# A change to a kernel

A Trainium2 kernel in raw Bass. Each change is traced through the code before it is run; then its result is given, and at the end why.

## The inputs

From the reference program:

~~~python
D_MODEL = 1024
BATCH = 1
SEQ = 1024
DEPTH = 1
CTX_LEN = 256
GRID_W = 64
MIX_WIDTH = D_MODEL
HY_WIDTH = MIX_WIDTH // 2
HG_WIDTH = MIX_WIDTH - HY_WIDTH
HG_HEADS = 4
HG_HEAD_DIM = HG_WIDTH // HG_HEADS
HY_ORDER = 2
HY_SHORT = 3
HY_BANDS = 16
HY_POS_DIM = 2 * HY_BANDS + 1
HY_FILTER_HIDDEN = 64
HY_DECAY_TARGET = 1e-2
HY_FAST_DECAY = 0.3
HY_SLOW_DECAY = 1.5
HY_WINDOW_SHIFT = 0.05
CHUNK = 64
N_EXPERTS = 16
CAPACITY_FACTOR = 2
EXPERT_FF = 2 * D_MODEL
IN_COLS = 3 * HY_WIDTH + 5 * HG_WIDTH
EPS = 1e-6
DEPTH_2 = 2
MIX_W = D_MODEL
FOURIER_W = MIX_W // 4
FOURIER_GROUPS = 4
FOURIER_GD = FOURIER_W // FOURIER_GROUPS
POOL_W = MIX_W // 4
POOL_WINDOWS = (2, 4, 8, 16)
POOL_GD = POOL_W // len(POOL_WINDOWS)
ATTN_W = MIX_W - FOURIER_W - POOL_W
QK_DIM = 64
V_DIM = 2 * QK_DIM
N_HEADS = ATTN_W // V_DIM
QK_W = N_HEADS * 2 * QK_DIM
Q_BLOCK = 128
ROPE_THETA = 10000.0
A_OFF = 0
B_OFF = A_OFF + FOURIER_W
Q_OFF = B_OFF + POOL_W
K_OFF = Q_OFF + QK_W
def setup_inputs(seed=0):
    out = dict(first_inputs(seed))
    for name, value in second_inputs(seed + 1).items():
        if name != "x":
            out[name + "_2"] = value
    return out
def setup_inputs(seed=0):
    import zlib
    import numpy as np
    out = dict(_drawn_inputs(seed))
    spreads = {}
    factors = {'ctx': 8.0,
     'c_ctx': 8.0,
     'hy_conv_b': 5.138,
     'hy_pos_b1': 3.801,
     'hy_freq1': 8.0,
     'hy_pos_b2': 3.218,
     'hy_freq2': 8.0,
     'hy_norm_g': 5.101,
     'hg_lb': 5.534,
     'hg_norm_g': 7.145,
     'norm2_g': 4.88,
     'ctx_2': 2.706,
     'norm_g_2': 4.217,
     'qk_norm_g_2': 8.0,
     'lam_vecs_2': 8.0,
     'subln_g_2': 7.177}
    for name, (base, spread) in spreads.items():
        noise = np.random.default_rng([zlib.crc32(name.encode()), seed]).standard_normal(out[name].shape)
        drawn = base * np.exp(spread * noise) if base else spread * noise
        out[name] = jnp.asarray(drawn.astype(out[name].dtype))
    for name, factor in factors.items():
        out[name] = (out[name] * factor).astype(out[name].dtype)
    return out
~~~

## The kernel

This version passes the check below. Parts that the changes do not touch are left out, as marked.

~~~python
import math
from contextlib import ExitStack, contextmanager
import concourse.bass as bass
import numpy as np
from concourse import mybir
F32 = mybir.dt.float32
F32R = mybir.dt.float32r
BF16 = mybir.dt.bfloat16
U32 = mybir.dt.uint32
ALU = mybir.AluOpType
ACT = mybir.ActivationFunctionType
AX = mybir.AxisListType.X
P = 128
D = 1024
KD = D // P
SEQ = 1024
NT = SEQ // P
CTX = 256
NC_ = CTX // P
TOK = SEQ + CTX
BANK = 512
GRID = 64
EPS = 1e-6
HY = 512
HG_HEADS = 4
LEVELS = 7
HFF = 64
POS = 33
E = 16
# ... lines 30 to 38 left out
QK = 64
class Chain:
    def __init__(self, sem):
        self.sem, self.n = sem, 0
# ... lines 43 to 47 left out
    def __init__(self, sem):
        self.sem, self.base = sem, 0
    def at(self, k):
        return self.base + 16 * k
    def close(self, k):
        self.base += 16 * k
class Core:
    def __init__(self, nc, io, tap):
        self.nc, self.io, self.tap = nc, io, tap
        self.stack = ExitStack()
        self.zeroed_sems, self.used_sems, self.retired_sems, self.n_stage_sems = [], [], [], 0
        self.dve = Chain(self.sem("dve_step_done"))
        self.act = Chain(self.sem("act_step_done"))
        self.pool = Chain(self.sem("pool_step_done"))
        self.load = [Lane(self.sem(f"load_done_{i}")) for i in range(12)]
        self.store = [Lane(self.sem(f"store_done_{i}")) for i in range(8)]
        self.hstore = [Lane(self.sem(f"store_done_hw_{i}")) for i in range(8)]
    def sem(self, name):
        return self.stack.enter_context(self.nc.semaphore(name))
# ... lines 67 to 72 left out
    def __init__(self, core, name):
        self.core, self.nc, self.name = core, core.nc, name
        self.stack = ExitStack()
# ... lines 76 to 79 left out
    def sb(self, name, shape, dt=F32):
        return self.stack.enter_context(self.nc.sbuf_tensor(f"{self.name}_{name}", shape, dt))
# ... lines 82 to 84 left out
    def sem(self, name):
        core = self.core
        s = core.zeroed_sems.pop() if core.zeroed_sems else core.sem(f"stage_{core.n_stage_sems}_{self.name}_{name}")
        core.n_stage_sems += 1
        core.used_sems.append(s)
        return s
# ... lines 91 to 94 left out
        core = self.core
        mine, core.used_sems = core.used_sems, []
# ... lines 97 to 105 left out
VEC_A = [("c", 8), ("c_ctx", 8), ("c_2", 8), ("c_ctx_2", 8), ("norm1_g", 8), ("norm2_g", 8),
# ... lines 107 to 110 left out
    def __init__(self, st, name, shape):
        self.high, self.low = st.sb(name + "_high", shape, F32R), st.sb(name + "_low", shape, F32R)
# ... lines 113 to 119 left out
    at, n = {}, 0
    for name, k in vec:
        at[name] = n
        n += k
    return at, n
AT_A, N_A = offsets(VEC_A)
# ... lines 126 to 130 left out
def stage_mods(core, ahead_w, ahead_x):
    nc, io = core.nc, core.io
    groups = [("ada_w", 0, g) for g in range(12)]
    RING, RP, RR = 3, 2, 4
# ... lines 135 to 138 left out
        raw = [st.sb(f"raw{i}", [P, KD, BANK]) for i in range(RING)]
# ... lines 140 to 145 left out
        lin, turns, wave = (st.sb(k, [HFF, SEQ]) for k in ("lin", "turns", "wave"))
# ... lines 147 to 151 left out
        biases, turned = st.sem("biases"), st.sem("turned")
# ... lines 153 to 155 left out
        for dst, vec, width in ((rows_a, VEC_A, P), (rows_b, VEC_B, P), (rows_c, VEC_C, HFF)):
# ... lines 157 to 320 left out
LATE = [(l, g) for l in range(2) for g in range(6)]
# ... lines 322 to 330 left out
class LateMods:
    RING, ROWS, N = 3, 4, len(LATE)
    def __init__(self, core, st):
        self.core, self.nc = core, core.nc
        self.raw = [st.sb(f"raw{i}", [P, KD, BANK]) for i in range(self.RING)]
        self.rows = [st.sb(f"rows{i}", [2, BANK]) for i in range(self.ROWS)]
        self.bank = st.banks(2)
        self.done, self.copied = (core.sem(f"late_{k}") for k in ("product", "rows_copied"))
        self.lane, self.kept = core.load[9:9 + self.RING], core.hstore[0:self.ROWS]
# ... lines 340 to 365 left out
    def close(self):
        for r in range(self.RING):
            self.lane[r].close(len(range(r, self.N - LATE_EARLY, self.RING)))
        for r in range(self.ROWS):
            self.kept[r].close(len(range(r, self.N - LATE_EARLY, self.ROWS)))
def stage_front(core, name, segs, order, groups, rope=None, space=None, late=None, given=None, follow=False, mod=None,
                ahead=None, filter_inputs=None):
    nc, io = core.nc, core.io
    tiles = [None] * (NT + NC_)
    for src, sc, sh, t0 in segs:
# ... lines 376 to 380 left out
    N, G = len(jobs), len(groups)
# ... lines 382 to 389 left out
    R = len(turned_of)
# ... lines 391 to 397 left out
    RX, RS, NB, KP = 4, 6, 4, 4
    with Stage(core, name) as st:
# ... lines 400 to 422 left out
        (rms_done, xn_done, turned, out_a, out_v, split, done, copied_a, copied_v, high, low, w_free) = (
            st.sem(k) for k in ("rms", "xn", "turned", "out_a", "out_v", "split", "product", "copied_a", "copied_v",
                                "high", "low", "w_free"))
# ... lines 426 to 467 left out
        with st.block() as block:
# ... lines 469 to 581 left out
            def _(act):
# ... lines 583 to 634 left out
                def place(c):
                    if c >= 2:
                        act.wait_ge(core.hstore[RS + c % 2].sem, core.hstore[RS + c % 2].at(stores_of(c % 2, c)))
                    for v in range(units[c + 1] - units[c]):
                        u = units[c] + v
                        act.wait_ge(rturned, u + 1)
                        src = bank[4 + u % 4][:, :].rearrange("p (h t) -> p h t", t=P)
                        if v < 2:
                            nc.scalar.activation(staged[c % 2][0][:, 4 * v:4 * v + 4, :], src, ACT.Copy).then_inc(rplaced, 1)
                        else:
                            nc.scalar.activation(staged[c % 2][1][0:QK, 0:HM:2, :], src[0:QK, :, :], ACT.Copy)
                            nc.scalar.activation(staged[c % 2][1][QK:P, 1:HM:2, :], src[QK:P, :, :], ACT.Copy).then_inc(rplaced, 1)
# ... lines 647 to 685 left out
            def _(pe):
# ... lines 687 to 697 left out
                def turn_heads(c):
                    pe.wait_ge(parted, c + 1)
                    for v in range(units[c + 1] - units[c]):
# ... lines 701 to 703 left out
                        for j in range(4):
                            if v < 2:
                                src = both[c % 2][:, (4 * v + j) * P:(4 * v + j + 1) * P]
                            else:
                                src = x[3][:, (c % 2) * BANK + j * P:(c % 2) * BANK + (j + 1) * P]
# ... lines 709 to 746 left out
            def _(dve):
# ... lines 748 to 755 left out
                def normalise(t):
                    dve.wait_ge(rms_done, t + 1)
                    step(nc.vector.reciprocal(rstd[:, t:t + 1], rms[:, t:t + 1]))
                    src = x2[t % 2] if rescaled_tile(t) else x[t % RX][:, :]
# ... lines 760 to 857 left out
        for j in range(2 if R else 0):
            core.hstore[RS + j].close(stores_of(j, R))
# ... lines 860 to 865 stand in the diff
    RS = 6
    with Stage(core, name) as st:
        st.sb("inputs", [P, KD * BANK + 4 * D])
        win, wave, w_in, skip = core.filter_in
# ... lines 870 to 874 left out
        fold = [[st.sb(f"sum{o}", [P, NT, HY]), st.sb(f"dif{o}", [P, NT, HY])] for o in range(2)]
# ... lines 876 to 881 left out
        bank = st.banks(8)
        windows, tables, high, split, wfold, whigh, wsplit, taps, windowed, summed, normed, gains, spec, scaled, \
# ... lines 884 to 889 stand in the diff
            @block.sync
            def _(sp):
                sp.dma_start(lag0[:, :], io["t_lag0"]).then_inc(windows, 16)
# ... lines 893 to 898 stand in the diff
                        row = (f + m * HF) * P
                        sp.dma_start(core.spectra[o, s, row:row + P, :], out[n % RS][:, :]
# ... lines 901 to 904 left out
            def _(pe):
                def tap(o, j):
                    u = o * NT + j
                    if u >= 2:
                        pe.wait_ge(windowed, u - 1)
# ... lines 910 to 950 left out
            def _(act):
                act.wait_ge(core.load[8].sem, core.load[8].at(2))
                nc.scalar.activation(wave_high[HFF:P, :], wave[HFF:P, :], ACT.Copy).then_inc(high, 1)
                nc.scalar.activation(hs[0:HFF, :], wave[0:HFF, :], ACT.Copy).then_inc(high, 1)
# ... lines 955 to 957 left out
                for u in range(2 * NT):
                    o, j = divmod(u, NT)
                    act.wait_ge(windowed, u + 1)
# ... lines 961 to 963 left out
                    nc.scalar.activation(whole[u % 2][:, 1, :], fold[o][1][:, j, :], ACT.Abs).then_inc(absd, 1)
            @block.gpsimd
            def _(pool):
                core.pool(pool, nc.gpsimd.memset(ones[:, :], 1.0))
                nc.gpsimd.memset(w_low[HFF:P, :, :, :].bitcast(F32), 0.0).then_inc(ones_set, 1)
                for i, (o, f, s) in enumerate(pairs):
                    pool.wait_ge(scaled, 2 * (i + 1))
                    for m in range(2):
                        n = 2 * i + m
                        if n >= RS:
                            pool.wait_ge(core.hstore[n % RS].sem, core.hstore[n % RS].at(n // RS))
# ... lines 975 to 980 stand in the diff
                def fold_weights(o):
                    nc.vector.tensor_tensor(w_fold[:, o, 0, :], w_in[o][:, 0, :], w_in[o][:, 1, :], ALU.add)
                    nc.vector.tensor_tensor(w_fold[:, o, 1, :], w_in[o][:, 0, :], w_in[o][:, 1, :], ALU.subtract).then_inc(wfold, 1)
                def split_weights(o):
                    dve.wait_ge(whigh, o + 1)
                    nc.vector.tensor_tensor(w_low[0:HFF, o, :, :], w_fold[0:HFF, o, :, :], w_high[0:HFF, o, :, :].bitcast(F32),
                                            ALU.subtract).then_inc(wsplit, 1)
                def window(o, j):
# ... lines 989 to 998 left out
                    nc.vector.tensor_tensor(fold[o][1][:, j, :], b, win[:, j, :], ALU.mult).then_inc(windowed, 1)
                def size(o, j):
# ... lines 1001 to 1003 left out
                    to = a if j else acc[o][:, :]
# ... lines 1005 to 1017 left out
                def scale(i):
# ... lines 1019 to 1021 left out
                    for odd in range(2):
                        dve.wait_ge(spec, 2 * i + odd + 1)
                        to = eo[odd][i % 2][:, :]
# ... lines 1025 to 1032 left out
                nc.vector.tensor_tensor(hs[HFF:P, :], wave[HFF:P, :], wave_high[HFF:P, :].bitcast(F32), ALU.subtract).then_inc(split, 1)
# ... lines 1034 to 1051 left out
                window(1, NT - 1)
                size(1, NT - 1)
# ... lines 1054 to 1061 stand in the diff
        core.load[11].close(1)
# ... lines 1063 to 1114 stand in the diff
                        nc.gpsimd.tensor_tensor(pq[0][:, f, :], prod[0][:, :], prod[1][:, :], ALU.add)
                        nc.gpsimd.tensor_tensor(pq[1][:, f, :], prod[2][:, :], prod[3][:, :],
                                                ALU.subtract).then_inc(filtered, 1)
            @block.scalar
            def _(act):
                for o in range(2):
                    for c in range(CH):
                        for s in range(2):
                            n = 2 * (o * CH + c) + s
                            act.wait_ge(turned, n + 1)
# ... lines 1125 to 1131 left out
                    for f in range(NT):
                        n = o * NT + f + RSP
                        if n < 2 * NT:
                            act.wait_ge(multiplied, n - RSP + 1)
                            act.dma_start(spec[n % RSP][:, :, :],
                                          core.spectra[n // NT, :, (n % NT) * P:(n % NT + 1) * P, :].rearrange("s p c -> p s c")
                                          ).then_inc(core.load[4 + n % RSP].sem, 16)
                    for c in range(CH):
# ... lines 1140 to 1146 stand in the diff
                            core.act(act, nc.scalar.activation(mix[CH + c][:, :], mix[2 * CH + c][:, :], ACT.Square))
                            nc.scalar.activation(mix[c][:, :], mix[2 * CH + c][:, :], ACT.Copy,
                                                 scale=core.col_a[:, AT_A["hy_norm_g"] + c:AT_A["hy_norm_g"] + c + 1]
                                                 ).then_inc(squared, 1)
                            act.wait_ge(squared, c + 1)
                            act.dma_start(core.mix_t[c * P:(c + 1) * P, :], mix[c][:, :]).then_inc(core.hstore[c].sem, 16)
# ... lines 1153 to 1155 left out
                for c in range(CH):
                    act.wait_ge(core.hstore[c].sem, core.hstore[c].at(1))
            @block.tensor
            def _(pe):
# ... lines 1160 to 1166 stand in the diff
                            for j in range(4):
                                last = nc.tensor.transpose(bank[s][:, j * P:(j + 1) * P],
# ... lines 1169 to 1183 stand in the diff
                        last.then_inc(spectrum, 1)
                    pe.wait_ge(filtered, NT * (o + 1))
                    pe.wait_ge(table, 64)
                    for c in range(CH):
                        n = o * CH + c
# ... lines 1189 to 1195 stand in the diff
                                k = s if even else 1 - s
                                last = nc.tensor.matmul(bank[2 + 2 * (n % 3) + s][:, :],
                                                        pq[k][:, f, c * P:(c + 1) * P], inv[k][:, f, :],
                                                        start=(i == 0), stop=(i == NT - 1))
                        last.then_inc(back, 1)
                pe.wait_ge(squared, CH)
                pe.wait_ge(ones_set, 1)
                for t in range(NT):
                    for c in range(CH):
                        last = nc.tensor.matmul(bank[0][:, t:t + 1], mix[CH + c][:, t * P:(t + 1) * P], ones[:, :],
                                                start=(c == 0), stop=(c == CH - 1))
                last.then_inc(ssq, 1)
# ... lines 1208 to 1227 stand in the diff
                        n = o * NT + f
                        dve.wait_ge(spectrum, n + 1)
                        dve.wait_ge(core.load[4 + n % RSP].sem, core.load[4 + n % RSP].at(n // RSP + 1))
# ... lines 1231 to 1233 left out
                        c_, d_ = spec[n % RSP][:, 0, :], spec[n % RSP][:, 1, :]
                        nc.vector.tensor_tensor(prod[0][:, :], p, c_, ALU.mult)
                        nc.vector.tensor_tensor(prod[1][:, :], q, d_, ALU.mult)
# ... lines 1237 to 1244 stand in the diff
                        dve.wait_ge(b_copied, n + 1)
                        step(nc.vector.tensor_tensor(sm[:, :], a, bsb[:, :], ALU.add))
                        step(nc.vector.tensor_tensor(df[:, :], a, bsb[:, :], ALU.subtract))
                        x = mix[(o + 1) * CH + c]
# ... lines 1249 to 1255 stand in the diff
                            dve.wait_ge(y_done, c + 1)
# ... lines 1257 to 1263 stand in the diff
            core.hstore[j].close(1)
def stage_hgrn(core, name="hgrn"):
    nc, io = core.nc, core.io
    H, TL = HG_HEADS, NT + NC_
    ORDER = [[NT + c for c in range(NC_)] + list(range(NT)), [NT + c for c in reversed(range(NC_))] + list(reversed(range(NT)))]
# ... lines 1269 to 1276 left out
    with Stage(core, name) as st:
# ... lines 1278 to 1289 left out
        S = [[st.sb(f"s{d}{i}", [P, NT, P]) for d in range(2)] for i in range(2)]
        s0 = st.sb("s0", [P, P])
        R = [st.sb(f"r{i}", [P, NP, UT, P]) for i in range(2)]
# ... lines 1293 to 1304 left out
        spare = R[1][:, :, :, :].rearrange("p j t c -> p j (t c)")
# ... lines 1306 to 1766 left out
def stage_mix_norm(core, raw, yo, hT, logits, name="mixout"):
    nc, io = core.nc, core.io
    H = HG_HEADS
    WP = 4
    RY, RX = 3, 4
# ... lines 1772 to 1788 left out
        hyena, gain, rooted, silu, gated, turned, placed, done, added, w_high, w_low, y_high, y_low = (
            st.sem(k) for k in ("hyena", "gain", "rooted", "silu", "gated", "turned", "placed", "product", "added",
                                "w_high", "w_low", "y_high", "y_low"))
# ... lines 1792 to 1849 left out
                def place(t):
                    act.wait_ge(turned, t + 1)
                    nc.scalar.activation(yT[:, 4:8, t * P:(t + 1) * P],
                                         bank[0][:, :].rearrange("p (k t) -> p k t", t=P), ACT.Copy,
                                         scale=core.col_a[:, AT_A["hg_norm_g"]:AT_A["hg_norm_g"] + 1]).then_inc(placed, 1)
                    act.wait_ge(placed, t + 1)
                    act.wait_ge(hyena if t < 2 else hyena_rest, 16)
                    if t >= RY:
                        act.wait_ge(done, 2 * (t - RY + 1))
                    nc.scalar.activation(y[t % RY].high[:, :, :], yT[:, :, t * P:(t + 1) * P], ACT.Copy).then_inc(y_high, 1)
# ... lines 1860 to 2030 left out
        src, cols = w[:, (i // 2) * BANK:(i // 2 + 1) * BANK], BANK
    else:
        q = i - 2 * FG
        src, cols = core.io["exp_w2"][0][e][q * BANK:(q + 1) * BANK, :], D
    sp.dma_start(raw[n % len(raw)][:, :].rearrange("p (k n) -> p k n", n=cols), src.rearrange("(k p) n -> p k n", p=P)
                 ).then_inc(core.load[n % len(raw)].sem, 16)
def stage_router(core, scores, raw, late, name="router"):
    nc, io = core.nc, core.io
# ... lines 2039 to 2041 left out
        aff, mx, sm = st.sb("aff", [P, NT, E]), st.sb("mx", [P, NT]), st.sb("sm", [P, NT])
        tv = st.sb("tv", [P, NT, E, 6], BF16)
        rest = [st.sb(f"rest{i}", [P, NT, E]) for i in range(2)]
# ... lines 2045 to 2053 left out
        inputs, less, exps, ready, turned, ranked, unturned, onehot, picked, ones_set = (st.sem(k) for k in (
            "inputs", "less", "exps", "ready", "turned", "ranked", "unturned", "onehot", "picked", "ones"))
# ... lines 2056 to 2149 left out
def stage_moe(core, raw, yo, follow, name="moe"):
    nc, io = core.nc, core.io
    RW, RP = len(raw), 3
    with Stage(core, name) as st:
# ... lines 2154 to 2168 left out
        with st.block() as block:
# ... lines 2170 to 2277 left out
            def _(act):
                def split_high(u):
# ... lines 2280 to 2284 left out
                    for s in range(2):
                        x, hi, _ = half_piece(u, s)
# ... lines 2287 to 2321 left out
            def _(dve):
                def split_low(u):
                    if u >= E * UNITS:
                        return
                    for s in range(2):
                        dve.wait_ge(high, 2 * u + s + 1)
                        x, hi, lo = half_piece(u, s)
# ... lines 2329 to 2365 left out
def lam_init(l):
    return 0.8 - 0.6 * math.exp(-0.3 * l)
def load_first_head(core, sp):
    for m in range(2):
        for dst, src in zip(core.head_parts, (core.q_parts, core.k_high, core.k_low)):
            sp.dma_start(dst[:, m, :].bitcast(F32), src[m, :, :]).then_inc(core.load[2 + m].sem, 16)
    sp.dma_start(core.head_v[:, :, :], core.v_tok[:, 0:P].rearrange("(t p) c -> p t c", p=P)).then_inc(core.load[0].sem, 16)
def stage_attend(core, l, tiles_q, y_att, ahead, name):
    nc, io = core.nc, core.io
# ... lines 2375 to 2381 stand in the diff
        return items[i][3] - items[i][2]
    gof, total = [], 0
    for i in range(N):
# ... lines 2385 to 2391 left out
    with Stage(core, name) as st:
# ... lines 2393 to 2395 left out
        lv, lp, ls, neg_lam = st.sb("lv", [P, 4, QK]), st.sb("lp", [P, 2, QK]), st.sb("ls", [P, 2]), st.sb("neg_lam", [P, 1])
# ... lines 2397 to 2402 left out
        scored, bounded, exped, inverted, scaled, mixed, turned, placed, odone, ocopied, vectors, lsum, lexp, lam = (
# ... lines 2404 to 2406 left out
        with st.block() as block:
            @block.sync
            def _(sp):
                def load_head(h):
                    if h >= 2:
                        sp.wait_ge(scored, 2 * (h - 1) * nq)
                    for m in range(2):
                        lane = core.load[2 + 2 * (h % 2) + m]
# ... lines 2415 to 2429 left out
            def _(pe):
                def score(i, m):
                    h, t, k0, k1 = items[i]
                    hb, tok = h % 2, slice(t * P, (t + 1) * P)
                    if i % nq == 0:
                        lane = core.load[2 + 2 * hb + m]
# ... lines 2436 to 2445 left out
                def turn(i, s):
                    if not 0 <= i < N or gof[i] + s >= gof[i + 1]:
                        return
                    gi, b0 = gof[i] + s, 4 * s
# ... lines 2450 to 2456 left out
                    last.then_inc(turned, 1)
                def values(i, s):
                    r = i - LAG - PAIR
                    if not 0 <= r < N:
                        return
                    g, part = r // PAIR, 2 * (r % PAIR) + s
                    h, i0 = groups[g]
                    k0, n = items[i0][2], blocks(i0)
                    if part == 0:
                        pe.wait_ge(placed, gof[i0 + PAIR])
                        pe.wait_ge(core.load[h % 2].sem, core.load[h % 2].at(h // 2 + 1))
                        if g:
                            pe.wait_ge(ocopied, g)
                    for b in range(n * part // 4, n * (part + 1) // 4):
                        last = nc.tensor.matmul(value_bank[:, 0:PAIR * P], v[h % 2][:, k0 + b, :], pT[g % 2][:, b, :],
                                                start=(b == 0), stop=(b == n - 1))
                    if part == 3:
                        last.then_inc(odone, 1)
                for i in range(steps):
                    if i < N:
# ... lines 2477 to 2487 stand in the diff
                    n = blocks(i) * P
                    act.wait_ge(bounded, 2 * i + m + 1)
                    if i > LAG:
                        act.wait_ge(turned, gof[i - LAG])
                    nc.scalar.activation(p[i % (LAG + 1)][m][:, 0:n], scores[m][:, 0:n], ACT.Exp,
                                         bias=nb[:, i, m:m + 1], accum_out=sums[:, i, m:m + 1]).then_inc(exped, 1)
                def place(i, s):
                    if not 0 <= i < N or gof[i] + s >= gof[i + 1]:
                        return
                    gi, b0 = gof[i] + s, 4 * s
                    g, col = i // PAIR, i % PAIR * P
                    n = min(4, blocks(i) - b0)
                    if g >= 2:
                        act.wait_ge(odone, g - 1)
# ... lines 2502 to 2517 stand in the diff
                for i in range(N):
                    n = blocks(i) * P
                    pool.wait_ge(inverted, i + 1)
                    b = p[i % (LAG + 1)][1][:, 0:n]
                    nc.gpsimd.tensor_scalar(b, b, rinv[:, i, 1:2], neg_lam[:, :], ALU.mult, ALU.mult).then_inc(scaled, 1)
            @block.vector
            def _(dve):
# ... lines 2525 to 2528 left out
                def mix(i):
                    n = blocks(i) * P
                    dve.wait_ge(scaled, i + 1)
                    a, b = p[i % (LAG + 1)]
# ... lines 2533 to 2545 stand in the diff
                        h, i0 = groups[g]
                        t0 = items[i0][1]
                        dve.wait_ge(odone, g + 1)
                        nc.vector.tensor_copy(y_att[:, h, t0 * P:(t0 + PAIR) * P], value_bank[:, 0:PAIR * P]).then_inc(ocopied, 1)
                    if i < N:
                        bound(i, 0)
# ... lines 2552 to 2561 stand in the diff
            core.load[2 + j].close(3 * HEADS2 // 2)
def load_out_weights(core, sp, l, raw, p):
    half, part = divmod(p, 2)
    sp.dma_start(raw[p % 2][:, :, :], core.io["w_out_2"][l][part * BANK:(part + 1) * BANK, half * BANK:(half + 1) * BANK].rearrange(
        "(k p) n -> p k n", p=P)).then_inc(core.load[3 + p % 2].sem, 16)
def stage_mix2(core, l, segs, a, tab, y_att, y_mix, raw, name):
    nc, io = core.nc, core.io
    TL = sum(n for _, n in segs)
    W = TL * P
    PADL, PADR = 16, 8
    RQ = 4
    with Stage(core, name) as st:
        eo = [st.sb(f"eo{i}", [P, 2, BANK]) for i in range(2)]
        tabc = [st.sb(f"tabc{i}", [P, NC_, CTX]) for i in range(2)]
        F = [[st.sb(f"f{cs}{c}", [P, W]) for c in range(2)] for cs in range(2)]
# ... lines 2577 to 2608 left out
        with st.block() as block:
# ... lines 2610 to 2721 left out
            def _(act):
# ... lines 2723 to 2733 left out
                for i, (cs, c, t0, nt) in enumerate(fjobs):
                    act.wait_ge(fdone, i + 1)
                    u_ = 2 * cs + c
                    if t0 < NT:
                        if u_ >= 2:
                            act.wait_ge(combined, u_ - 1)
                        to, n = eo[u_ % 2][:, 0 if t0 == 0 else 1, :], BANK
                    else:
                        to, n = F[cs][c][:, SEQ:W], CTX
# ... lines 2743 to 2825 left out
    nc, io = core.nc, core.io
# ... lines 2827 to 2928 left out
def build_program(nc, io, out, tap=None, upto=99):
    core = Core(nc, io, tap)
    with core.stack:
        core.ident = core.keep("ident", [P, P])
        core.col_a, core.col_b = core.keep("col_a", [P, N_A]), core.keep("col_b", [P, N_B])
        core.col_c = core.keep("col_c", [HFF, 4])
        core.lb = core.keep("lb", [P, 2, 8])
        core.mod1 = core.keep("mod1", [P, 48, 2])
        core.mod2 = [core.keep(f"mod2_{l}", [P, 24, 2]) for l in range(2)]
        core.sc = [core.keep(f"sc{i}", [P, 8]) for i in range(7)]
        core.eps, core.silu = core.keep("eps", [P, 1]), core.keep("silu", [P, 32])
        core.hy_rms, core.hy_rstd = core.keep("hy_rms", [P, NT]), core.keep("hy_rstd", [P, NT])
        core.moe_idx, core.moe_gate = core.keep("moe_idx", [P, E], U32), core.keep("moe_gate", [P, E])
        core.mod_rows = [core.dram("mod_rows1", [2, 48 * P]), core.dram("mod_rows2", [2, 24 * P]),
                         core.dram("mod_rows3", [2, 24 * P])]
# ... lines 2944 to 2947 left out
    io = core.io
    core.hy_wave = core.dram("hy_wave", [HFF, SEQ])
    with Stage(core, "first") as st:
        raw, x = st.sb("raw", [P, KD, BANK]), [st.sb(f"x{i}", [P, D]) for i in range(4)]
# ... lines 2952 to 2959 left out
    io = core.io
    win, (wave, w0, w1, skips) = given
    core.filter_in = win, wave, [w[:, :].rearrange("p (s c) -> p s c", s=2) for w in (w0, w1)], [
        skips[:, o * HY:(o + 1) * HY] for o in range(2)]
# ... lines 2964 to 2973 left out
    core.proj_t = core.dram("proj_t", [24 * P, TOK])
    core.vg = core.dram("vg", [TOK, 2 * BANK])
    m = core.mod1
    groups = []
    for src, dst, tiles in ((4, 0, NT + NC_), (7, 1, NT)):
# ... lines 2979 to 2981 left out
    for src, dst, ctx in ((0, 0, False), (1, 1, False), (2, 2, False), (3, 3, False), (5, 4, True), (6, 5, True)):
# ... lines 2983 to 2992 left out
    core.spectra = core.dram("spectra", [2, 2, SEQ, HY])
    stage_filter(core)
def run_hyena(core, out):
    core.mix_t = core.dram("mix_t", [D, SEQ])
    stage_hyena(core)
def run_hgrn(core, out):
    core.hg_o = core.dram("hg_o", [SEQ, HG_HEADS * P])
    stage_hgrn(core)
def run_moe(core, out):
    core.x1 = core.dram("x1", [SEQ, D])
    core.xn2 = core.dram("xn2", [SEQ, D])
    core.scattered = core.sem("moe_scattered")
    core.shared = Stage(core, "shared")
    with Stage(core, "first_head") as sf:
        core.head_parts = [sf.sb(k, [P, 2, TOK], F32R) for k in ("q", "k_high", "k_low")]
        core.head_v = sf.sb("v", [P, NT + NC_, P])
    core.z = core.shared.sb("z", [P, ZN])
    with Stage(core, "moe_w") as sw:
        raw = [core.z[:, ZN - KD * BANK:ZN], core.z[:, 0:KD * BANK], sw.sb("raw2", [P, KD * BANK])]
# ... lines 3012 to 3034 left out
    def __init__(self, raw, yo, gap):
        parts = lambda b, n: [b[:, i * (KD * BANK // n):(i + 1) * (KD * BANK // n)] for i in range(n)]
        self.raw = raw[0][:, :].rearrange("p (k n) -> p k n", n=BANK)
        self.x = parts(raw[1], 4)
        self.out = parts(raw[2], 8)[0:6]
        self.spare = parts(raw[2], 4)[3]
        self.junk = gap
        self.mod = (gap[0:48, 0:P], gap[0:48, P:2 * P])
        self.y = [b[:, :] for b in yo]
# ... lines 3044 to 3053 left out
def run_second_front(core, l, space=None, given=None, ahead=None, mod=None):
    io = core.io
    nctx = NC_ if l == 0 else 0
    if l == 0:
        core.x2 = core.dram("x2", [SEQ, D])
        core.x3, core.ctx3 = core.dram("x3", [SEQ, D]), core.dram("ctx3", [CTX, D])
        core.a_tok, core.b_t = core.dram("a_tok", [TOK, 256]), core.dram("b_t", [256, TOK])
# ... lines 3061 to 3197 left out
~~~

## The check

Each version is built for the chip and then run in the instruction-level simulator with its race detector on. The run must end, and the outputs must be finite and agree with the reference within bounds. A version can fail by a data race, a semaphore race, a deadlock, NaN or inf, wrong values, a read of memory that it has not written, or a refusal by the build. The simulator fills memory that was never written with NaN and refuses most reads of bytes that still belong to an earlier tile.

## Change 1, to the kernel above

~~~diff
--- before.py
+++ after.py
@@ -860,6 +860,33 @@
         if space:
             for j in range(2):
                 core.store[j].close(NT // 2)
+HY_RAW, HY_EARLY = 2, 3
+class HyenaStart:
+    def __init__(self, core):
+        win, wave, w_in, skip = core.filter_in
+        rest = win[:, :, :].rearrange("p j c -> p (j c)")
+        self.raw = [rest[:, i * SEQ:(i + 1) * SEQ] for i in range(HY_RAW)]
+        self.fold = [[rest[:, HY_RAW * SEQ + (2 * i + s) * (SEQ // 2):HY_RAW * SEQ + (2 * i + s + 1) * (SEQ // 2)]
+                      for s in range(2)] for i in range(2)]
+        self.mix = [wave[:, :]] + [w[:, :, :].rearrange("p s c -> p (s c)") for w in w_in]
+        self.spare = skip[0]
+def load_hyena_raw(core, sp, i):
+    sp.dma_start(core.hyena_start.raw[i % HY_RAW], core.proj_t[i * P:(i + 1) * P, 0:SEQ]
+                 ).then_inc(core.load[i % HY_RAW].sem, 16)
+def short_conv(core, step, i, to):
+    w0, b0 = AT_A["hy_conv_w"], AT_A["hy_conv_b"]
+    nc, raw = core.nc, core.hyena_start.raw[i % HY_RAW]
+    w = [core.col_a[:, w0 + 12 * j + i:w0 + 12 * j + i + 1] for j in range(3)]
+    r, m = raw.rearrange("p (r c) -> p r c", c=GRID), to.rearrange("p (r c) -> p r c", c=GRID)
+    step(nc.vector.tensor_scalar(to, raw, w[1], core.col_a[:, b0 + i:b0 + i + 1], ALU.mult, ALU.add))
+    step(nc.vector.scalar_tensor_tensor(m[:, :, 1:GRID], r[:, :, 0:GRID - 1], w[0], m[:, :, 1:GRID], ALU.mult, ALU.add))
+    return nc.vector.scalar_tensor_tensor(m[:, :, 0:GRID - 1], r[:, :, 1:GRID], w[2], m[:, :, 0:GRID - 1], ALU.mult, ALU.add)
+def hyena_half(tile, h):
+    return tile[:, 0:SEQ // 2] if h == 0 else tile[:, SEQ - 1:SEQ // 2 - 1:-1]
+def hyena_fold(core, n, lo, hi):
+    add, sub = core.hyena_start.fold[n % 2]
+    core.nc.gpsimd.tensor_tensor(add, lo, hi, ALU.add)
+    return core.nc.gpsimd.tensor_tensor(sub, lo, hi, ALU.subtract)
 def stage_filter(core, name="filter"):
     nc, io = core.nc, core.io
     HF = NT // 2
@@ -884,6 +911,8 @@
             final, ones_set, absd = (st.sem(k) for k in (
                 "windows", "tables", "wave_high", "wave_split", "w_fold", "w_high", "w_split", "taps",
                 "windowed", "summed", "normed", "gains", "spec", "scaled", "final", "ones", "abs"))
+        core.hyena_start = start = HyenaStart(core)
+        conv_done = st.sem("conv")
         pairs = [(o, f, s) for o in range(2) for f in range(HF) for s in range(2)]
         NPAIR = len(pairs) // 2
         with st.block() as block:
@@ -893,6 +922,14 @@
                 sp.dma_start(tab[0][:, :, :], io["t_lag_cos"].rearrange("(j p) k -> p j k", p=P)).then_inc(tables, 16)
                 sp.dma_start(tab[1][:, :, :], io["t_lag_sin"].rearrange("(j p) k -> p j k", p=P)).then_inc(tables, 16)
                 for i, (o, f, s) in enumerate(pairs):
+                    if i == NPAIR + 1:
+                        sp.wait_ge(windowed, 2 * NT)
+                        sp.wait_ge(wsplit, 2)
+                        for c in range(HY_RAW):
+                            load_hyena_raw(core, sp, c)
+                    if i == NPAIR + 4:
+                        sp.wait_ge(conv_done, 1)
+                        load_hyena_raw(core, sp, 2)
                     for m in range(2):
                         n = 2 * i + m
                         sp.wait_ge(final, n + 1)
@@ -975,6 +1012,10 @@
                         a, b = (eo[0], eo[1]) if s == 0 else (eo[1], eo[0])
                         nc.gpsimd.tensor_tensor(out[n % RS][:, :], a[i % 2][:, :], b[i % 2][:, :],
                                                 ALU.subtract if m else ALU.add).then_inc(final, 1)
+                    if i in (NPAIR + 5, NPAIR + 6):
+                        c = i - NPAIR - 5
+                        pool.wait_ge(conv_done, c + 1)
+                        hyena_fold(core, c, *(hyena_half(start.mix[c], h) for h in range(2)))
             @block.vector
             def _(dve):
                 step = lambda ins: core.dve(dve, ins)
@@ -1054,8 +1095,15 @@
                 gain_of(1)
                 for i in range(NPAIR, 2 * NPAIR):
                     scale(i)
+                    c = {NPAIR + 2: 0, NPAIR + 3: 1, NPAIR + 6: 2}.get(i)
+                    if c is not None:
+                        lane = core.load[c % HY_RAW]
+                        dve.wait_ge(lane.sem, lane.at(c // HY_RAW + 1))
+                        short_conv(core, step, c, start.mix[c]).then_inc(conv_done, 1)
         for j in range(RS):
             core.hstore[j].close(len(range(j, 2 * len(pairs), RS)))
+        for j in range(HY_RAW):
+            core.load[j].close(len(range(j, HY_EARLY, HY_RAW)))
         core.load[8].close(2)
         core.load[9].close(4)
         core.load[10].close(2)
@@ -1063,52 +1111,54 @@
 def stage_hyena(core, name="hyena"):
     nc, io = core.nc, core.io
     CH, TH = HY // P, SEQ // 2
-    RAW, RSP = 2, 4
+    RAW, RSP = HY_RAW, 4
     with Stage(core, name) as st:
-        raw = [st.sb(f"raw{i}", [P, SEQ]) for i in range(RAW)]
-        mix = [st.sb(f"mix{i}", [P, SEQ]) for i in range(3 * CH)]
+        start = core.hyena_start
+        st.sb("started", [P, KD * BANK + 4 * D])
+        mix = start.mix + [st.sb(f"mix{i}", [P, SEQ])[:, :] for i in range(HY_EARLY, 3 * CH)]
         fwd = [st.sb("fwd_add", [P, 4, SEQ]), st.sb("fwd_sub", [P, 4, SEQ])]
         inv = [st.sb("inv_add", [P, NT, TH]), st.sb("inv_sub", [P, NT, TH])]
         spec = [st.sb(f"spec{i}", [P, 2, HY]) for i in range(RSP)]
-        fs = [[st.sb(f"fold{s}{i}", [P, TH]) for s in "ad"] for i in range(2)]
+        fs = start.fold
         u = [st.sb("u_add", [P, 4, HY]), st.sb("u_sub", [P, 4, HY])]
         pq = [st.sb("p", [P, NT, HY]), st.sb("q", [P, NT, HY])]
         prod = [st.sb(f"prod{i}", [P, TH]) for i in range(4)]
-        bsb, sm, df = st.sb("bsb", [P, TH]), prod[2], prod[3]
+        bsb, sm, df = start.spare, prod[2], prod[3]
         ones = st.sb("ones", [P, 1])
         bank = st.banks(8)
         (table, lohi, folded, turned, u_ready, spectrum, multiplied, filtered, back, b_copied, used, y_done,
          squared, ssq, rooted, ones_set) = (st.sem(k) for k in (
              "table", "lohi", "folded", "turned", "u_ready", "spectrum", "multiplied", "filtered", "back",
              "b_copied", "used", "y_done", "squared", "ssq", "rooted", "ones"))
-        w0, b0 = AT_A["hy_conv_w"], AT_A["hy_conv_b"]
-        order = [0, 1, 2, 3, 4, 5, 6, 7, 8, 9, 10, 11]
-        def half(tile, h):
-            return tile[:, 0:TH] if h == 0 else tile[:, SEQ - 1:TH - 1:-1]
+        half = hyena_half
+        def raw_lane(i):
+            return core.load[i % RAW], i // RAW + 1 - len(range(i % RAW, HY_EARLY, RAW))
         with st.block() as block:
             @block.sync
             def _(sp):
-                between = {3: ("t_fwd_add", fwd[0]), 4: ("t_fwd_sub", fwd[1]), 7: ("t_inv_add", inv[0]), 9: ("t_inv_sub", inv[1])}
-                for i in order:
-                    if i in between:
-                        src, dst = between[i]
+                tables = {4: ("t_fwd_sub", fwd[1]), 7: ("t_inv_add", inv[0]), 9: ("t_inv_sub", inv[1])}
+                load_hyena_raw(core, sp, HY_EARLY)
+                sp.dma_start(fwd[0][:, :, :], io["t_fwd_add"].rearrange("(j p) k -> p j k", p=P)).then_inc(table, 16)
+                for i in range(HY_EARLY + 1, 3 * CH):
+                    if i in tables:
+                        src, dst = tables[i]
                         sp.dma_start(dst[:, :, :], io[src].rearrange("(j p) k -> p j k", p=P)).then_inc(table, 16)
-                    if i >= RAW:
-                        sp.wait_ge(used, i - RAW + 1)
-                    sp.dma_start(raw[i % RAW][:, :], core.proj_t[i * P:(i + 1) * P, 0:SEQ]
-                                 ).then_inc(core.load[i % RAW].sem, 16)
+                    if i - RAW >= HY_EARLY:
+                        sp.wait_ge(used, i - RAW - HY_EARLY + 1)
+                    load_hyena_raw(core, sp, i)
             @block.gpsimd
             def _(pool):
                 nc.gpsimd.memset(ones[:, :], 1.0).then_inc(ones_set, 1)
                 for o in range(2):
                     for c in range(CH):
                         n = o * CH + c
-                        pool.wait_ge(lohi, n + 1)
-                        if n >= 2:
-                            pool.wait_ge(turned, 2 * (n - 1))
+                        if n < 2:
+                            continue
+                        if n >= HY_EARLY:
+                            pool.wait_ge(lohi, n + 1 - HY_EARLY)
+                        pool.wait_ge(turned, 2 * (n - 1))
                         lo, hi = (half(mix[c], 0), half(mix[c], 1)) if o == 0 else (mix[c][:, 0:TH], mix[c][:, TH:SEQ])
-                        nc.gpsimd.tensor_tensor(fs[n % 2][0][:, :], lo, hi, ALU.add)
-                        nc.gpsimd.tensor_tensor(fs[n % 2][1][:, :], lo, hi, ALU.subtract).then_inc(folded, 1)
+                        hyena_fold(core, n, lo, hi).then_inc(folded, 1)
                     for f in range(NT):
                         n = o * NT + f
                         pool.wait_ge(multiplied, n + 1)
@@ -1140,7 +1190,7 @@
                         n = o * CH + c
                         act.wait_ge(back, n + 1)
                         if n:
-                            act.wait_ge(lohi if n <= CH else y_done, CH + n if n <= CH else n - CH)
+                            act.wait_ge(lohi if n <= CH else y_done, CH - HY_EARLY + n if n <= CH else n - CH)
                         nc.scalar.activation(bsb[:, :], bank[2 + 2 * (n % 3) + 1][:, :], ACT.Copy).then_inc(b_copied, 1)
                         if o:
                             act.wait_ge(y_done, c + 1)
@@ -1160,7 +1210,8 @@
                 for o in range(2):
                     for c in range(CH):
                         n = o * CH + c
-                        pe.wait_ge(folded, n + 1)
+                        if n >= 2:
+                            pe.wait_ge(folded, n - 1)
                         for s in range(2):
                             if 2 * n + s >= 2:
                                 pe.wait_ge(u_ready, 2 * n + s - 1)
@@ -1169,15 +1220,16 @@
                                                            fs[n % 2][s][:, j * P:(j + 1) * P], core.ident[:, :])
                             last.then_inc(turned, 1)
                     pe.wait_ge(u_ready, 2 * CH * (o + 1))
-                    pe.wait_ge(table, 32)
                     for f in range(NT):
                         n = o * NT + f
                         if n >= 3:
                             pe.wait_ge(multiplied, n - 2)
                         if f < 3 and o:
-                            pe.wait_ge(lohi, 2 * CH)
+                            pe.wait_ge(lohi, 2 * CH - HY_EARLY)
                         for s in range(2):
                             src = u[s] if f < NT // 2 else u[1 - s]
+                            if n == 0:
+                                pe.wait_ge(table, 16 * (s + 1))
                             for j in range(4):
                                 last = nc.tensor.matmul(bank[2 + 2 * (n % 3) + s][:, :], fwd[s][:, j, f * P:(f + 1) * P],
                                                         src[:, j, :], start=(j == 0), stop=(j == 3))
@@ -1189,7 +1241,7 @@
                         if c == 0:
                             pe.wait_ge(multiplied, NT * (o + 1))
                         if c == 3:
-                            pe.wait_ge(lohi if o == 0 else y_done, CH + 1 if o == 0 else 1)
+                            pe.wait_ge(lohi if o == 0 else y_done, CH + 1 - HY_EARLY if o == 0 else 1)
                         for s in range(2):
                             for i, f in enumerate(list(range(NT))):
                                 even = f < NT // 2
@@ -1208,20 +1260,13 @@
             @block.vector
             def _(dve):
                 step = lambda ins: core.dve(dve, ins)
-                def short_conv(i):
-                    dve.wait_ge(core.load[i % RAW].sem, core.load[i % RAW].at(i // RAW + 1))
-                    w = [core.col_a[:, w0 + 12 * j + i:w0 + 12 * j + i + 1] for j in range(3)]
-                    r = raw[i % RAW][:, :].rearrange("p (r c) -> p r c", c=GRID)
-                    m = mix[i][:, :].rearrange("p (r c) -> p r c", c=GRID)
-                    step(nc.vector.tensor_scalar(mix[i][:, :], raw[i % RAW][:, :], w[1], core.col_a[:, b0 + i:b0 + i + 1],
-                                                 ALU.mult, ALU.add))
-                    step(nc.vector.scalar_tensor_tensor(m[:, :, 1:GRID], r[:, :, 0:GRID - 1], w[0], m[:, :, 1:GRID],
-                                                        ALU.mult, ALU.add))
-                    return nc.vector.scalar_tensor_tensor(m[:, :, 0:GRID - 1], r[:, :, 1:GRID], w[2],
-                                                          m[:, :, 0:GRID - 1], ALU.mult, ALU.add)
-                for i in range(CH):
-                    short_conv(i).then_inc(used, 1)
-                    dve.wait_ge(used, i + 1)
+                def conv(i):
+                    lane, count = raw_lane(i)
+                    dve.wait_ge(lane.sem, lane.at(count))
+                    short_conv(core, step, i, mix[i]).then_inc(used, 1)
+                    dve.wait_ge(used, i - HY_EARLY + 1)
+                for i in range(HY_EARLY, CH):
+                    conv(i)
                     dve.sem_inc(lohi, 1)
                 for o in range(2):
                     for f in range(NT):
@@ -1237,8 +1282,7 @@
                         nc.vector.tensor_tensor(prod[2][:, :], q, c_, ALU.mult)
                         nc.vector.tensor_tensor(prod[3][:, :], p, d_, ALU.mult).then_inc(multiplied, 1)
                         if o == 0:
-                            short_conv(CH + f).then_inc(used, 1)
-                            dve.wait_ge(used, CH + f + 1)
+                            conv(CH + f)
                     for c in range(CH):
                         n = o * CH + c
                         a = bank[2 + 2 * (n % 3)][:, :]
@@ -1249,7 +1293,7 @@
                         if o == 0:
                             nc.vector.tensor_tensor(mix[c][:, 0:TH], sm[:, :], half(x, 0), ALU.mult)
                             nc.vector.tensor_tensor(mix[c][:, TH:SEQ], df[:, :], half(x, 1), ALU.mult).then_inc(lohi, 1)
-                            dve.wait_ge(lohi, CH + c + 1)
+                            dve.wait_ge(lohi, CH - HY_EARLY + c + 1)
                         else:
                             nc.vector.tensor_tensor(x[:, 0:TH], sm[:, :], half(x, 0), ALU.mult)
                             nc.vector.tensor_tensor(half(x, 1), df[:, :], half(x, 1), ALU.mult).then_inc(y_done, 1)
@@ -1257,7 +1301,7 @@
                 dve.wait_ge(rooted, 1)
                 step(nc.vector.reciprocal(core.hy_rstd[:, :], core.hy_rms[:, :]))
         for j in range(RAW):
-            core.load[j].close(3 * CH // RAW)
+            core.load[j].close(3 * CH // RAW - len(range(j, HY_EARLY, RAW)))
         for j in range(RSP):
             core.load[4 + j].close(2 * NT // RSP)
         for j in range(CH):
@@ -2375,7 +2419,7 @@
     TL = NT + NC_
     items = [(h, t, 0 if t < NT else NT, TL) for h in range(HEADS2) for t in tiles_q]
     N = len(items)
-    LAG, PAIR = 2, 2
+    LAG, PAIR = 3, 2
     groups = [(h, h * len(tiles_q) + t) for h in range(HEADS2) for t in range(0, len(tiles_q), PAIR)]
     last_group = {h: g for g, (h, _) in enumerate(groups)}
     def blocks(i):
@@ -2477,11 +2521,11 @@
                         score(i, 0)
                     turn(i - LAG, 0)
                     values(i, 0)
+                    values(i, 1)
                     turn(i - LAG, 1)
                     if i < N:
                         score(i, 1)
                     turn(i - LAG, 2)
-                    values(i, 1)
             @block.scalar
             def _(act):
                 def exps(i, m):
@@ -2502,16 +2546,17 @@
                     act.wait_ge(turned, gi + 1)
                     nc.scalar.activation(pT[g % 2][:, b0:b0 + n, col:col + P],
                                          turn_bank[:, 0:n * P].rearrange("p (b t) -> p b t", t=P), ACT.Copy).then_inc(placed, 1)
-                act.wait_ge(lsum, 1)
-                nc.scalar.activation(ls[:, :], ls[:, :], ACT.Exp).then_inc(lexp, 1)
                 for i in range(N + LAG):
                     place(i - LAG, 0)
-                    place(i - LAG, 1)
                     if i < N:
                         exps(i, 0)
+                    place(i - LAG, 1)
                     place(i - LAG, 2)
                     if i < N:
                         exps(i, 1)
+                    if i == 0:
+                        act.wait_ge(lsum, 1)
+                        nc.scalar.activation(ls[:, :], ls[:, :], ACT.Exp).then_inc(lexp, 1)
             @block.gpsimd
             def _(pool):
                 pool.wait_ge(lam, 1)
@@ -2533,13 +2578,15 @@
                     nc.vector.scalar_tensor_tensor(a[:, 0:n], a[:, 0:n], rinv[:, i, 0:1], b[:, 0:n],
                                                    ALU.mult, ALU.add).then_inc(mixed, 1)
                 step = lambda ins: core.dve(dve, ins)
-                dve.wait_ge(vectors, 16)
-                lvv = lv[:, :, :].rearrange("p (a b) d -> p a b d", b=2)
-                step(nc.vector.tensor_tensor(lp[:, :, :], lvv[:, :, 0, :], lvv[:, :, 1, :], ALU.mult))
-                nc.vector.tensor_reduce(ls[:, :], lp[:, :, :], AX, ALU.add).then_inc(lsum, 1)
-                dve.wait_ge(lexp, 1)
-                step(nc.vector.tensor_tensor(neg_lam[:, :], ls[:, 1:2], ls[:, 0:1], ALU.subtract))
-                nc.vector.tensor_scalar(neg_lam[:, :], neg_lam[:, :], lam_init(l), None, ALU.subtract).then_inc(lam, 1)
+                def lam_products():
+                    dve.wait_ge(vectors, 16)
+                    lvv = lv[:, :, :].rearrange("p (a b) d -> p a b d", b=2)
+                    step(nc.vector.tensor_tensor(lp[:, :, :], lvv[:, :, 0, :], lvv[:, :, 1, :], ALU.mult))
+                    nc.vector.tensor_reduce(ls[:, :], lp[:, :, :], AX, ALU.add).then_inc(lsum, 1)
+                def lam_difference():
+                    dve.wait_ge(lexp, 1)
+                    step(nc.vector.tensor_tensor(neg_lam[:, :], ls[:, 1:2], ls[:, 0:1], ALU.subtract))
+                    nc.vector.tensor_scalar(neg_lam[:, :], neg_lam[:, :], lam_init(l), None, ALU.subtract).then_inc(lam, 1)
                 for i in range(steps + 1):
                     g = finished(i - 1)
                     if g is not None:
@@ -2552,10 +2599,14 @@
                     if 1 <= i <= N:
                         dve.wait_ge(exped, 2 * i)
                         nc.vector.reciprocal(rinv[:, i - 1, :], sums[:, i - 1, :]).then_inc(inverted, 1)
+                    if i == 1:
+                        lam_difference()
+                    if 2 <= i <= N + 1:
+                        mix(i - 2)
                     if i < N:
                         bound(i, 1)
-                    if 1 <= i <= N:
-                        mix(i - 1)
+                    if i == 0:
+                        lam_products()
         for j in range(2):
             core.load[j].close(HEADS2 // 2)
         for j in range(4):
~~~

### Trace

1. The diff in order.
 - `HyenaStart` and helpers: views over `win`, `wave`, `w_in`, `skip[0]`; DMA `load_hyena_raw`; `short_conv`; `hyena_fold`.
 - `stage_filter`: new semaphore `conv_done`; sync loads rows 0, 1, 2 on `load[0]`/`load[1]`; pool folds 0 and 1; DVE convolves 0, 1, 2; two lanes are closed.
 - `stage_hyena`: tiles replaced by the views; `raw_lane`; new table order; shifted counts of `lohi`, `folded`, `used`; the wait on `table` is divided.
 - `stage_attend`: `LAG` 2 to 3; PE, ACT and DVE orders change; the lambda work moves into the loops.

2. Do the views fit their bytes? The placeholder is `KD * BANK + 4 * D` = 8192 elements. `raw` takes 0 to 2047 of `win`, and the four folds of 512 take 2048 to 4095. Three mix tiles take the next three 1024-column pieces, and `spare` the first 512 columns of skips. Nothing overlaps, and `started` reserves the same size first in its stage.

3. Filter loads. `pairs` has 16 entries, so `NPAIR` is 8. At i=9 sync has already waited for `final` 18, then waits `windowed` 16 and `wsplit` 2, and loads rows 0 and 1. DVE windows precede `scale(8)`, on which `final` 18 depends, so `win` is free. At i=12 sync waits `conv_done` 1, which the third instruction of convolution 0 raises after two `step` waits. Row 2 then reuses raw 0. Lane counts are `at(1)`, `at(1)`, `at(2)`, and the closes are 2 and 1. These agree.

4. Can the filter hang? DVE does convolution 0 after `scale(10)`, 1 after `scale(11)`, 2 after `scale(14)`. Row 2 needs sync at i=12, which needs the finals of i=11, produced from `scale(11)`. Pool waits `conv_done` 1 and 2 at i=13 and 14, both raised by then. No cycle. Folds go to elements 2048 and up, whose window readers ran earlier on DVE.

5. Are folds 0, 1 and mix 2 complete when hyena reads them without a wait? The stage boundary orders them; its lines are left out. The attend stage shows the same reliance: the last `ocopied` increment has no printed waiter, though `y_att` feeds a later stage. No fault follows from the printed lines.

6. Hyena space, since it is tight: started 32, nine mix tiles 36, fwd 32, inv 32, spec 16, u 16, pq 32, prod 8 KiB: 204 KiB or 208896 bytes, plus `ones`. The Trainium skill gives about 208 KiB usable, 212992 bytes. The printed kept tiles other than `col_a` and `col_b` come to roughly 1.9 KiB. The two column tiles are at most a few hundred bytes each if their rows were turned from at most 128 partitions. That fits by about 1 KiB; left-out allocations cannot be added.

7. Hyena counts. Row 3: `load[1]`, count 2-1=1. Row 4: `load[0]`, count 3-2=1. Row 11: `load[1]`, count 6-1=5. The closes are 4 and 5, matching rows 4, 6, 8, 10 and 3, 5, 7, 9, 11. Sync before row 5 waits `used` 1, raised by row 3's convolution, which frees raw 1. Pool n=2 waits `turned` 2, n=3 waits `lohi` 1, n=4 waits `lohi` 2, n=7 waits 5; `lohi` reaches 1+4. PE waits `folded` n-1: 1 for n=2 and 6 for n=7. ACT at n=1 waits `lohi` 2, and PE at c=3 waits 2. All shift consistently.

8. The table wait. Removed: `pe.wait_ge(table, 32)`. Added: `if n == 0: pe.wait_ge(table, 16 * (s + 1))`. Sync issues row 3, then `t_fwd_add` with `.then_inc(table, 16)`. The next loop trip is i=4, which is in `tables`, so `t_fwd_sub` is issued with `.then_inc(table, 16)` at once. `i - RAW` is 2, so not even the `used` wait stands there, and it would come after the issue anyway. Does `table` 16 mean that `fwd[0]` has landed?

9. The Trainium skill, on why a DMA increments its semaphore by 16, says that up to 16 engines each add their share as their data lands, that only the full count means landed, and that two DMAs in flight on one semaphore can fill the count together. Here 10 increments from the first and 6 from the second make 16 with part of `fwd[0]` missing. Sharing the sync queue is no closure: the same skill page states completion is not FIFO per issuing engine. PE then reads `fwd[0][:, j, ...]` for s=0. Other PE waits before it, `u_ready` 8 and the folds, concern convolution data and do not order `fwd_add`. The suspicion stands.

10. The later waits on this semaphore: at 32, can `t_inv_add` help? It is issued at i=7, after row 6's wait for `used` 2, hence after convolution 4, hence after `multiplied` 1 and the first spectrum, which follow the wait at 32. So 32 is exact, and 64 is the total. Only the wait at 16 is ambiguous.

11. Attend with `LAG` 3. `p` has four slots; `exps(i)` waits `turned` `gof[i-3]`, which covers item i-4, the slot's former owner. `mix(i-2)` runs at DVE trip i, so item i-3 is mixed at trip i-1, before PE trip i turns it. ACT reaches `lsum` after both exps of trip 0; DVE raises it after `bound(0, 1)`, and takes `lexp` at trip 1. ACT place 0, exps, place 1 matches PE turn 0, turn 1, score 1. Group g's place at trip 2g+3 waits for values that end at PE trip 2g+2. No cycle. The extra slot costs about 10 KiB if `p` spans 1280 columns; that stage's total is left out.

12. Weighing. The filter, the shifted counts and attend close on the printed lines. The one fault is the wait for 16 on `table`, which increments of two unordered DMAs can satisfy. It is met in the first forward transform of hyena, and the ambiguity exists on every schedule, though the wrong read only on some. The forecast is a semaphore race report, with the residual chance that the checker treats same-queue loads as ordered.

Verdict before the run: it fails with a semaphore race (chance of passing: 14 in 100).

### Result

The version failed with a semaphore race.

~~~text
SemaphoreRace: PE (I-4910) waits for semaphore $161 stage_30_front1_w_free >= 16, which can be met by SP (I-4658) (incremented it to 16) and also by SP (I-4659) (incremented it to 32): on hardware the wait may pass after either.
~~~

## Trying a fix

Steps 8 and 9 found this fault. In the message PE waits for 16; SP I-4658 raises the count to 16 and I-4659 to 32, matching `t_fwd_add` and `t_fwd_sub` on `table`. The printed name `stage_30_front1_w_free` is likely a reused semaphore's first name. Separate semaphores keep the divided wait and both loads in flight.

~~~diff
--- before.py
+++ after.py
@@ -1132,4 +1132,5 @@
              "b_copied", "used", "y_done", "squared", "ssq", "rooted", "ones"))
         half = hyena_half
+        fwd_table = st.sem("fwd_table")
         def raw_lane(i):
             return core.load[i % RAW], i // RAW + 1 - len(range(i % RAW, HY_EARLY, RAW))
@@ -1139,5 +1140,5 @@
                 tables = {4: ("t_fwd_sub", fwd[1]), 7: ("t_inv_add", inv[0]), 9: ("t_inv_sub", inv[1])}
                 load_hyena_raw(core, sp, HY_EARLY)
-                sp.dma_start(fwd[0][:, :, :], io["t_fwd_add"].rearrange("(j p) k -> p j k", p=P)).then_inc(table, 16)
+                sp.dma_start(fwd[0][:, :, :], io["t_fwd_add"].rearrange("(j p) k -> p j k", p=P)).then_inc(fwd_table, 16)
                 for i in range(HY_EARLY + 1, 3 * CH):
                     if i in tables:
@@ -1230,5 +1231,5 @@
                             src = u[s] if f < NT // 2 else u[1 - s]
                             if n == 0:
-                                pe.wait_ge(table, 16 * (s + 1))
+                                pe.wait_ge(table if s else fwd_table, 16)
                             for j in range(4):
                                 last = nc.tensor.matmul(bank[2 + 2 * (n % 3) + s][:, :], fwd[s][:, j, f * P:(f + 1) * P],
@@ -1236,5 +1237,5 @@
                         last.then_inc(spectrum, 1)
                     pe.wait_ge(filtered, NT * (o + 1))
-                    pe.wait_ge(table, 64)
+                    pe.wait_ge(table, 48)
                     for c in range(CH):
                         n = o * CH + c
~~~

`fwd_table` gets one DMA, so 16 is exact. On `table`, 16 can only mean `t_fwd_sub`: `t_inv_add` is issued after `used` 2, which follows `multiplied` 1 and thus PE's wait. Three DMAs total 48, the new last wait. One more stage semaphore is needed, with the pool's headroom unprinted. Attend's reordered loops come later and could hide a second fault; their printed counts close, so a pass is likely. Chance of passing: 84 in 100.

The patched version passed the check.

The run confirms that, with `t_fwd_add` alone on `fwd_table`, both waits for 16 and the wait for 48 pass the race detector. The patch cures the fault and adds no order; it gives up one more stage semaphore. The pass also settles the forecast's doubts about semaphores and attend for this check. The name's origin remains a likely reading, resting on left-out lines. The patched version was not run on a chip.

## Why change 1 failed

While two loads on one semaphore can be in flight together, a partial count does not say which load landed. The message shows the checker applying this, and the Trainium skill's DMA page gives the reason: engines finish independently, and completion is not FIFO per issuing engine. Before the change `pe.wait_ge(table, 32)` needed both forward loads in full, so neither could stand in for the other. By that page a chip can be harmed: matmuls may read parts of `fwd[0]` that have not landed. No chip run is shown.

The trace in hindsight. Right, by the real cause; steps 8 and 9 decided it, and step 10 rightly kept the fault to the wait at 16. Step 2 rested on the left-out lines that place the filter's inputs in the placeholder, step 5 on the left-out stage boundary and the attend comparison, and step 6 on an estimate of the kept tiles. The patched version keeps the views, tiles, folds, lane counts and attend order untouched, so its pass settles those doubts, space included, for this check. Step 12's residual, that same-queue loads might count as ordered, is settled by the message: for this wait they do not.

To carry over. When one wait for the sum of two DMA loads is split into a wait per load, check whether the loads share a semaphore and can be in flight together; if they do, a partial count does not say which load landed. If the later load is issued only after the wait has passed, as `t_inv_add` is here, the partial count is exact.
